# A change to a kernel

A Trainium2 kernel in Tile. Each change is traced through the code before it is run; then its result is given, and at the end why.

## The inputs

From the reference program:

~~~python
D_MODEL = 1024
BATCH = 1
SEQ = 256
DEPTH = 1
HEAD_DIM = 64
N_HEADS_FOX = 8
N_HEADS_MOBA = 8
FOX_WIDTH = N_HEADS_FOX * HEAD_DIM
MOBA_WIDTH = N_HEADS_MOBA * HEAD_DIM
MIX_WIDTH = FOX_WIDTH + MOBA_WIDTH
IN_WIDTH = 3 * FOX_WIDTH + 3 * MOBA_WIDTH + N_HEADS_FOX
Q_BLOCK = 128
MOBA_BLOCK = 256
MOBA_TOPK = 3
MOBA_Q_CHUNK = 64
NUM_BUCKETS = 32
MAX_DISTANCE = 128
N_EXPERTS = 32
TOP_K = 4
D_EXPERT = D_MODEL
SWIGLU_LIMIT = 7.0
SWIGLU_ALPHA = 1.702
EXPERT_ROW_BLOCK = 128
RMS_EPS = 1e-6
D_FF = 2816
F_GROUPS = 4
F_GROUP_CH = 128
F_WIDTH = F_GROUPS * F_GROUP_CH
DA_HEADS = 4
DA_HEAD_DIM = 64
DA_V_DIM = 2 * DA_HEAD_DIM
QK_WIDTH = DA_HEADS * 2 * DA_HEAD_DIM
V_WIDTH = DA_HEADS * DA_V_DIM
GATE_WIDTH = 2 * D_MODEL
IN_WIDTH_2 = F_WIDTH + 2 * QK_WIDTH + V_WIDTH + GATE_WIDTH
REL_BUCKETS = 32
REL_MAX_DIST = 128
NORM_EPS = 1e-6
SUBLN_EPS = 1e-5
_drawn_inputs = setup_inputs
def setup_inputs(seed=0):
    out = dict(first_inputs(seed))
    for name, value in second_inputs(seed + 1).items():
        if name != "x":
            out[name + "_2"] = value
    return out
def setup_inputs(seed=0):
    import zlib
    import numpy as np
    out = dict(_drawn_inputs(seed))
    spreads = {}
    factors = {'g_post_ffn': 3.39,
     'b_router': 2.841,
     'b_gate_up': 8.0,
     'b_down': 8.0,
     'ffn1_norm_2': 6.884,
     'mix_norm_2': 4.402,
     'lambda_q2_2': 37.52,
     'lambda_k2_2': 200.0,
     'subln_g_2': 179.325,
     'ffn2_norm_2': 29.562,
     'final_norm_2': 22.516,
     'rel_bias_2': 7.101,
     'lambda_k1_2': 4.118}
    for name, (base, spread) in spreads.items():
        noise = np.random.default_rng([zlib.crc32(name.encode()), seed]).standard_normal(out[name].shape)
        drawn = base * np.exp(spread * noise) if base else spread * noise
        out[name] = jnp.asarray(drawn.astype(out[name].dtype))
    for name, factor in factors.items():
        out[name] = (out[name] * factor).astype(out[name].dtype)
    return out
~~~

## The kernel

This version passes the check below. Parts that the changes do not touch are left out, as marked.

~~~python
import numpy as np
from contextlib import ExitStack
import concourse.bass as bass
import concourse.tile as tile
from concourse import mybir
import concourse._compat as _compat
def _quiet(msg, *args, **kwargs):
    pass
_compat.warn_once_per_call_stack = _quiet
_compat.log.warn_once_per_call_stack = _quiet
try:
    bass.log.warn_once_per_call_stack = _quiet
# ... lines 13 to 16 left out
BF = mybir.dt.bfloat16
I32 = mybir.dt.int32
U8 = mybir.dt.uint8
AF = mybir.ActivationFunctionType
OP = mybir.AluOpType
ET = mybir.EngineType
PSUM = bass.MemoryType.PSUM
AX = mybir.AxisListType
T, D, KD = 256, 1024, 8
NE, SL = 32, 64
FF, NFF = 2816, 22
RING = 6
NEG = -1.0e30
BIG = 1.0e6
_V = {}
_n = 0
# ... lines 33 to 39 stand in the diff
def _consts():
    p = np.arange(128)
    ident = np.eye(128)
    ones = np.ones((128, 128))
    iota = np.tile(np.arange(64), 2)[None, :] + np.zeros((128, 1))
    sel3 = np.zeros((128, 32))
    for j in range(3):
        sel3[32 * j:32 * j + 32] = np.eye(32)
    sel4 = np.zeros((128, 8))
    for g in range(4):
        sel4[32 * g:32 * g + 8] = np.eye(8)
    c1 = np.concatenate([ident, ones, iota, sel3, sel4], axis=1).astype(np.float32)
    mask = np.where(np.arange(256)[None, :] <= 128 + p[:, None], 0.0, NEG)
    q = np.arange(256)[None, :]
    tri = np.concatenate([p[:, None] <= q, (128 + p[:, None]) <= q], axis=1)
# ... lines 55 to 65 left out
    bucket = np.where(d < 16, d, 15 + sum((d >= t).astype(int) for t in thr))
    oh = np.zeros((128, 384))
    oh[bucket, np.arange(384)] = 1.0
    c2 = np.concatenate([mask, tri, strict, sel16, ab, np.eye(128)[::-1], oh], axis=1).astype(np.float32)
# ... lines 70 to 75 left out
    f = np.concatenate([cs[:128], cs[128:], ss[:128], ss[128:], cc, sc], axis=1)
    return c1, c2, np.ascontiguousarray(f.astype(np.float32))
BID_THR = [1, 2, 3, 4, 5, 6, 7, 8, 12, 16, 23, 32, 46, 64, 91]
OVERFLOW_IFS = True
def build(tc, A, out, dbg=None):
# ... lines 81 to 83 left out
    ctx.enter_context(tc.manual_schedule())
    keep = ctx.enter_context(tc.tile_pool(name="keep", bufs=1))
    rings = []
    def open_ring(n):
        cm = tc.tile_pool(name=f"ring{len(rings)}", bufs=1, reuse_waits="tile")
        rings.append({"pool": cm.__enter__(), "cm": cm, "slots": [None] * n})
    def close_ring():
        rings.pop()["cm"].__exit__(None, None, None)
    open_ring(4)
    open_ring(RING - 4)
    dram = ctx.enter_context(tc.tile_pool(name="scratch", bufs=1, space=bass.MemoryType.DRAM))
# ... lines 95 to 97 left out
    xT = keep.tile([128, KD, T], F32, name="xT")
    vecs = keep.tile([128, NVEC], F32, name="vecs")
    c1 = keep.tile([128, 424], F32, name="c1")
    nc.sync.dma_start(vecs, A["vecs"])
    nc.sync.dma_start(c1, A["c1"])
    ident, ones, iota, sel3 = c1[:, 0:128], c1[:, 128:256], c1[:, 256:384], c1[:, 384:416]
    sel4 = c1[:, 416:424]
    def V(name, j=None):
        a, b = _V[name]
        return vecs[:, a:b] if j is None else vecs[:, a + j:a + j + 1]
    plan = []
    def add(key, src, cols=4096, parts=128):
        plan.append((key, src, cols, parts))
    for j in (0, 2):
        add(("ada", j), A["ada"][j])
    add(("win", 0), A["win"][0])
    for j in (1, 3):
        add(("ada", j), A["ada"][j])
    for j in (1, 2):
        add(("win", j), A["win"][j])
        if j == 1:
            add(("small",), None)
            add(("bexp",), A["bexp"], 3072, 96)
    for j in (3, 5):
        add(("win", j), A["win"][j])
    for j in range(4, 12):
        add(("ada", j), A["ada"][j])
        if j == 6:
            add(("win", 4), A["win"][4])
    for j in range(2):
        add(("wout", j), A["wout"][j])
    for e in range(NE):
        for j in range(4):
            add(("gu", e, j), A["w_gate_up"][e, 256 * j:256 * j + 256, :].rearrange("(k p) f -> p k f", p=128))
        for j in range(2):
            add(("dn", e, j), A["w_down"][e, 512 * j:512 * j + 512, :].rearrange("(k p) f -> p k f", p=128))
    def plan_ffn(n):
        for c in range(11):
            add((n, "gu", c), A[n + "_gu"][c])
            if c % 2 == 0:
                k0 = 2 * c
                nk = min(4, NFF - k0)
                add((n, "dn", c // 2), A[n + "_wd"][128 * k0:128 * (k0 + nk), :].rearrange("(k p) f -> p k f", p=128),
                    1024 * nk)
    plan_ffn("ffn1")
    for j in (1, 2, 3, 0):
        add(("win2", j), A["win2"][j])
    for j in (4, 5, 6, 7):
        add(("win2", j), A["win2"][j])
    add(("wf",), A["wf"])
    add(("wa",), A["wa"])
    for j in range(2):
        add(("wout2", j), A["wout2"][j])
    plan_ffn("ffn2")
    index = {it[0]: i for i, it in enumerate(plan)}
    tiles = {}
# ... lines 154 to 159 stand in the diff
            key, src, cols, parts = plan[i]
            if src is None:
                state["small"]()
# ... lines 163 to 169 stand in the diff
            _, r, n = min(free)
            rings[r]["slots"][n] = i
            t = rings[r]["pool"].tile([128, 4096], F32, name=f"ring{n}")
            dst = t[0:parts, 0:cols]
            if len(src.shape) == 3:
                dst = dst.rearrange("p (k f) -> p k f", k=src.shape[1])
            nc.sync.dma_start(dst, src)
            tiles[i] = t
            state["issued"] += 1
    def chunk(key):
        return tiles[index[key]]
    def release(key):
        i = index[key]
# ... lines 183 to 185 left out
    def split(pool, src, shape, tag, bufs, pattern=None):
        hi = pool.tile(shape, F32R, name=tag + "h", bufs=bufs)
        lo = pool.tile(shape, F32R, name=tag + "l", bufs=bufs)
# ... lines 189 to 191 left out
    class Stream:
        def __init__(self, pool, pieces, bufs):
            self.pool, self.pieces, self.bufs = pool, pieces, bufs
            self.made, self.used, self.t = 0, 0, {}
        def _make(self, n):
            while self.made < min(n, len(self.pieces)):
                key, view, last = self.pieces[self.made]
                if key and index[key] not in tiles:
# ... lines 200 to 205 left out
                if len(src.shape) == 3:
                    dh = hi[:, :].rearrange("p (k n) -> p k n", k=src.shape[1])
                    dl = lo[:, :].rearrange("p (k n) -> p k n", k=src.shape[1])
# ... lines 209 to 212 left out
                self.t[self.made] = (hi, lo)
                self.made += 1
# ... lines 215 to 220 left out
    def cols(key, kk=KD, tiles_=4):
# ... lines 222 to 249 left out
    pa = fa.enter_context(tc.tile_pool(name="pa", bufs=1, side="right"))
    ps = fa.enter_context(tc.tile_pool(name="psa", bufs=2, space=PSUM))
# ... lines 252 to 256 left out
    wr = keep.tile([128, KD, NE], F32, name="wr")
    wf = pa.tile([128, KD, 128], F32, name="vb")
    nc.gpsimd.memset(wf, 0.0)
    nc.sync.dma_start(xT, A["xT"])
    def small():
        for i in range(2):
            nc.sync.dma_start(wf[:, :, 8 * i:8 * i + 8], A["win_f"])
        nc.sync.dma_start(c2, A["c2"][:, 0:1036])
        nc.sync.dma_start(oh, A["c2"][0:32, 1036:1420])
        nc.sync.dma_start(rb, A["rel_bias"])
        nc.sync.dma_start(wr, A["w_router"].rearrange("(k p) e -> p k e", p=128))
# ... lines 268 to 283 left out
    rs = rstd_of(pa, pss, D, 1e-6, lambda: pa.tile([128, T], F32, name="sq", bufs=3))
# ... lines 285 to 287 left out
    mod = keep.tile([128, 48], F32, name="mod")
    pieces = cols(("win", 0))
    pieces = pieces[0::2] + pieces[1::2] + cols(("win", 1))
# ... lines 291 to 293 left out
    pq_ = cols(("win", 3))
    for j in range(4):
        pieces += pq_[2 * j:2 * j + 2] + pv_[2 * j:2 * j + 2]
    pieces += cols(("win", 4))
# ... lines 298 to 339 left out
    gm = keep.tile([128, KD], F32, name="gm")
# ... lines 341 to 358 left out
    def gain(name, sc0, g):
        a = keep.tile([128, KD], F32, name=name)
        nc.vector.scalar_tensor_tensor(a, mod[:, sc0:sc0 + 8], 1.0, V(g), op0=OP.add, op1=OP.mult)
        return a
    biasM = keep.tile([128, 8, T], F32, name="bias8")
    def moba_table():
# ... lines 365 to 371 left out
        nc.sync.dma_start(biasM, bass.AP(tensor=tap.tensor, offset=tap.offset, ap=[[1, 128], [384, 8], [1, T]]))
# ... lines 373 to 399 left out
    bg = keep.tile([128, 3072], BF, name="bg")
    rest = {}
    def expert_bias(i):
# ... lines 403 to 407 left out
        if i < 8:
            nc.scalar.activation(bg[0:96, s[0]], b[0:96, s[0]], AF.Copy)
            nc.gpsimd.tensor_tensor(r[0][0:64], b[0:64, s[0]], bg[0:64, s[0]], op=OP.subtract)
        if 1 <= i < 9:
            nc.scalar.activation(bg[0:64, s[1]], r[1][0:64], AF.Copy)
            nc.gpsimd.tensor_tensor(r[1][0:32], r[1][0:32], bg[0:32, s[1]], op=OP.subtract)
        if i >= 2:
            nc.vector.tensor_copy(bg[0:32, s[2]], r[2][0:32])
# ... lines 416 to 435 left out
    az = pa.tile([16, T], F32, name="sq", bufs=3)
# ... lines 437 to 440 left out
    nc.vector.scalar_tensor_tensor(az, z, -1.0, z, op0=OP.mult, op1=OP.max)
    nc.scalar.activation(az, az, AF.Exp, scale=-1.0)
    nc.vector.tensor_scalar(az, az, 1.0, None, op0=OP.add)
    nc.scalar.activation(az, az, AF.Ln)
    nc.vector.scalar_tensor_tensor(z, z, 0.0, az, op0=OP.min, op1=OP.subtract)
    def cum_of(hd):
        cum[hd] = pa.tile([16, T], F32, name="cumS", bufs=2)
        nc.gpsimd.tensor_scalar(cum[hd], cum["A"], sel16[0:16, hd:hd + 1], None, op0=OP.mult)
    def forget_a():
        p = ps.tile([128, 2, 16], F32, name="sc", bufs=2)
        for tt in range(2):
            nc.tensor.transpose(p[:, tt], z[:, 128 * tt:128 * tt + 128], ident[0:16, 0:16])
        nc.vector.tensor_copy(lfT, p)
    def forget_b():
        pc = ps.tile([16, T], F32, name="sc", bufs=2)
        for tt in range(2):
            nc.tensor.matmul(pc, lhsT=lfT[:, tt], rhs=tri[:, T * tt:T * tt + T], start=(tt == 0), stop=(tt == 1))
        cum["A"] = pa.tile([16, T], F32, name="z")
        nc.vector.tensor_scalar(cum["A"], pc, ab[0:16, 0:1], ab[0:16, 1:2], op0=OP.mult, op1=OP.add)
# ... lines 460 to 469 left out
    for tt, p in enumerate(proj_tok(ws, [ps.tile([128, 512], F32, name="mm") for _ in range(2)], hh, hl, between)):
# ... lines 471 to 474 left out
    def scores(h):
# ... lines 476 to 492 left out
        nm = pa.tile([128, 2], F32, name="nm", bufs=2)
        sm = pa.tile([128, 2], F32, name="sm", bufs=4)
        b = mask if fox else biasM[:, hd]
        for i, (c0, c1_, b0) in enumerate(((0, 128, 128), (128, 384, 0))):
            nc.vector.tensor_tensor_reduce(out=s[:, c0:c1_], in0=p[:, c0:c1_], in1=b[:, b0:256], scale=-1.0,
                                           scalar=3.0e38, op0=OP.add, op1=OP.min, accum_out=nm[:, i:i + 1])
            nc.scalar.activation(s[:, c0:c1_], s[:, c0:c1_], AF.Exp, bias=nm[:, i:i + 1], scale=-1.0,
                                 accum_out=sm[:, i:i + 1])
# ... lines 501 to 585 left out
    gtm = keep.tile([128, KD], F32, name="gtm")
    gtf = keep.tile([128, KD], F32, name="gtf")
# ... lines 588 to 624 left out
    rs = rstd_of(pa, pss, D, 1e-6, lambda: pa.tile([128, T], F32, name="sq", bufs=3))
# ... lines 626 to 631 left out
    shb = pa.tile([128, D], F32, name="vb")
# ... lines 633 to 646 left out
        for tt in range(2):
# ... lines 648 to 659 left out
    for tt in range(2):
# ... lines 661 to 665 left out
    for tt in range(2):
# ... lines 667 to 671 left out
    nc.vector.tensor_scalar(rv, psq, 1.0 / D, 1e-6, op0=OP.mult, op1=OP.add)
# ... lines 673 to 677 left out
    posm = keep.tile([128, 2, NE], F32, name="posm")
    gate = keep.tile([128, 2, NE], F32, name="gate")
    cnt = keep.tile([1, NE + 1], I32, name="cnt")
    lgk = keep.tile([128, KD, NE], F32, name="wr")
    lg, mk = lgk[:, 0:2], lgk[:, 2:4]
    for tt in range(2):
# ... lines 684 to 686 left out
    nm2 = keep.tile([128, 2], F32, name="nm2")
    gs = keep.tile([128, 2], F32, name="gs")
    for tt in range(2):
# ... lines 690 to 694 left out
    h2t = keep.tile([128, 2, D], F32, name="bias8")
    todo = []
    for tt in range(2):
        for c in range(2):
            o = h2t[:, tt, 512 * c:512 * c + 512]
            sh = shb[:, 512 * c:512 * c + 512]
            if c:
                nc.scalar.activation(o, pt_[c, tt], AF.Copy, scale=rs2[:, tt:tt + 1])
                nc.gpsimd.tensor_add(o, o, sh)
            else:
                todo.append((o, pt_[c, tt], rs2[:, tt:tt + 1], sh))
    nc.vector.scalar_tensor_tensor(*todo[0], op0=OP.mult, op1=OP.add)
    pp = ps.tile([128, 2, NE], F32, name="sc", bufs=2)
    nc.tensor.matmul(pp[:, 0], lhsT=strict, rhs=mk[:, 0], start=True, stop=True, skip_group_check=True)
    nc.tensor.matmul(pp[:, 1], lhsT=ones, rhs=mk[:, 0], start=True, stop=False, skip_group_check=True)
    nc.tensor.matmul(pp[:, 1], lhsT=strict, rhs=mk[:, 1], start=False, stop=True, skip_group_check=True)
    pcnt = ps.tile([1, NE], F32, name="sc", bufs=2)
    for tt in range(2):
# ... lines 713 to 718 stand in the diff
    nc.vector.tensor_reduce(cnt[:, NE:NE + 1], pcnt, axis=AX.X, op=OP.max)
    dump("posm", posm)
    fa.close()
# ... lines 722 to 727 stand in the diff
    big = ExitStack()
    pacc = big.enter_context(tc.tile_pool(name="pacc", bufs=1, space=PSUM, side="right", reuse_waits="tile"))
# ... lines 730 to 750 stand in the diff
    def gather(S):
        p = ps.tile([128, 512], F32, name="rot", bufs=2)
        for tt in range(2):
            for h in range(2):
                nc.tensor.matmul(p[64 * h:64 * h + 64], lhsT=S[:, tt], rhs=h2t[:, tt, 512 * h:512 * h + 512],
                                 start=(tt == 0), stop=(tt == 1), skip_group_check=True)
        x = pe.tile([128, 512], F32, name="glu", bufs=1)
# ... lines 758 to 764 stand in the diff
            nc.tensor.transpose(p[:, 128 * tt:128 * tt + 128], Sg[:, tt], ident)
        s = pe.tile([128, T], F32, name="SgT" + ("z" if r else ""), bufs=1)
# ... lines 767 to 773 stand in the diff
        pg = ps.tile([128, 512], F32, name="h", bufs=2)
        pl_ = ps.tile([128, 512], F32, name="h", bufs=2)
        lse = sel[0:96, e:e + 1].to_broadcast([96, SL])
        for j in range(4):
            w = None if r else chunk(("gu", e, j)).rearrange("p (k f) -> p k f", k=2)
            for i, p in enumerate((pg, pl_)):
                if j == 0:
                    for hf in range(2):
                        c = 1024 * i + 512 * hf
                        nc.tensor.matmul(p[64 * hf:64 * hf + 64], lhsT=lse, rhs=bg[0:96, c:c + 512], start=True,
                                         stop=False, skip_group_check=True)
                for kk in range(2):
                    k = 2 * j + kk
                    if r:
                        wk = again(A["w_gate_up"][e, 128 * k:128 * k + 128, 1024 * i:1024 * i + 1024])
                    else:
                        wk = w[:, kk, 1024 * i:1024 * i + 1024]
                    x = xe[:, k % 4, 64 * (k // 4):64 * (k // 4) + 64]
                    for hf in range(2):
                        nc.tensor.matmul(p[64 * hf:64 * hf + 64], lhsT=x, rhs=wk[:, 512 * hf:512 * hf + 512],
                                         start=False, stop=(k == KD - 1), skip_group_check=True)
            if hook:
                hook(j)
        g = pe.tile([128, 512], F32, name="glu", bufs=1)
        nc.vector.tensor_scalar(g, pg, 7.0, None, op0=OP.min)
        s = pe.tile([128, 512], F32, name="sig", bufs=1)
        nc.scalar.activation(s, g, AF.Sigmoid, scale=1.702)
        l = pe.tile([128, 512], F32, name="yz" if r else "lin", bufs=1)
        nc.vector.tensor_scalar(l, pl_, 7.0, -7.0, op0=OP.min, op1=OP.max)
        nc.vector.scalar_tensor_tensor(l, l, 1.0, g, op0=OP.add, op1=OP.mult)
        nc.vector.tensor_mul(l, l, s)
        return l
    def actT(a, t=None):
        p = ps.tile([128, 4, 128], F32, name="rot", bufs=2)
        for j in range(4):
            nc.tensor.transpose(p[:, j], a[:, 128 * j:128 * j + 128], ident)
        if t is None:
            t = pe.tile([128, 4, 128], F32, name="aT", bufs=1)
        nc.scalar.activation(t, p, AF.Copy)
        return t
    def down(e, at, r=0):
        py = ps.tile([128, 512], F32, name="h", bufs=2)
        lse = sel[0:96, e:e + 1].to_broadcast([96, SL])
        for oh_ in range(2):
            c = 2048 + 512 * oh_
            nc.tensor.matmul(py[64 * oh_:64 * oh_ + 64], lhsT=lse, rhs=bg[0:96, c:c + 512], start=True, stop=False,
                             skip_group_check=True)
        for c in range(2):
            w = None if r else chunk(("dn", e, c)).rearrange("p (k f) -> p k f", k=4)
            for j in range(4):
                if r:
                    wk = again(A["w_down"][e, 512 * c + 128 * j:512 * c + 128 * j + 128, :])
# ... lines 826 to 835 left out
        if e % 2 == 0:
            pair["y"] = pe.tile([128, D], F32, name="y", bufs=1)
        o = 64 * (e % 2)
        nc.scalar.activation(pair["y"][o:o + 64, 0:512], py[0:64], AF.Copy)
        nc.vector.tensor_copy(pair["y"][o:o + 64, 512:1024], py[64:128])
    pair = {}
    def combine2(s):
        y = pair["y"]
# ... lines 844 to 851 left out
    def slots_q(e, n, shape, tag, g=None):
        po = pe.tile([128, 2], F32, name="poz", bufs=1)
        nc.vector.tensor_scalar(po, posm[:, :, e], -64.0, None, op0=OP.add)
        S = pe.tile(shape, F32, name=tag, bufs=1)
        for tt in range(2):
            nc.vector.tensor_scalar(S[:, tt, 0:32 * n].rearrange("p (g s) -> p g s", g=n),
                                    iota[:, None, 0:32].to_broadcast([128, n, 32]), po[:, tt:tt + 1],
                                    None if g is None else gate[:, tt, e:e + 1], op0=OP.is_equal,
                                    **({} if g is None else {"op1": OP.mult}))
        return S
    def gather_q(e, xe, p):
        S = slots_q(e, 1, [128, 2, SL], "Sz")
        for tt in range(2):
            for g in range(4):
                nc.tensor.matmul(p[32 * g:32 * g + 32, 0], lhsT=S[:, tt, 0:32], rhs=h2t[:, tt, T * g:T * g + T],
# ... lines 867 to 871 left out
        nc.scalar.activation(xe, p[:, 1], AF.Copy)
    def gate_up_q(e, xe, p, ks):
        lse = sel[0:96, e:e + 1].to_broadcast([96, 32])
        for k in ks:
            w = chunk(("gu", e, max(k, 0) // 2)).rearrange("p (k f) -> p k f", k=2)
            for g in range(4):
                c = slice(512 * g, 512 * g + 512)
                if k < 0:
                    nc.tensor.matmul(p[32 * g:32 * g + 32], lhsT=lse, rhs=bg[0:96, c], start=True, stop=False,
                                     skip_group_check=True)
                else:
                    x = 128 * (k % 2) + 32 * (k // 2)
                    nc.tensor.matmul(p[32 * g:32 * g + 32], lhsT=xe[:, x:x + 32], rhs=w[:, k % 2, c], start=False,
# ... lines 885 to 893 left out
    def down_q(e, l):
# ... lines 895 to 897 left out
        at = pe.tile([128, 4, 64], F32, name="aTq")
# ... lines 899 to 901 left out
        lse = sel[0:96, e:e + 1].to_broadcast([96, 32])
        for o in range(2):
            nc.tensor.matmul(p[64 * o:64 * o + 32], lhsT=lse, rhs=bg[0:96, 2048 + 512 * o:2560 + 512 * o], start=True,
                             stop=False, skip_group_check=True)
        for j in range(4):
            for o in range(2):
                for c in range(2):
                    w = chunk(("dn", e, c)).rearrange("p (k f) -> p k f", k=4)
                    g = 64 * o + 32 * c
                    nc.tensor.matmul(p[g:g + 32], lhsT=at[:, j, 32 * c:32 * c + 32],
                                     rhs=w[:, j, 512 * o:512 * o + 512], start=(c == 1 and j == 0), stop=(j == 3),
                                     skip_group_check=True)
        y = pe.tile([128, 512], F32, name="yz", bufs=1)
# ... lines 915 to 927 stand in the diff
                ti = pe.tile([128, D], I32, name="y", bufs=1)[:, 0:shape[1]]
                nc.vector.tensor_scalar(ti, t, by, None, op0=op)
# ... lines 930 to 936 stand in the diff
            return hi, lo
        kh, kl = hl(pk, [128, T], "pk")
        qh, ql = hl(pq, [128, 2], "pq")
        rel = pe.tile([128, 2, T], F32, name="glu", bufs=1)
        for a in range(2):
            r1 = pe.tile([128, D], F32, name="y", bufs=1)[:, 0:T]
# ... lines 943 to 958 stand in the diff
            if b == 0:
                nc.vector.tensor_copy(bias2[:, h], val[:, :, None].to_broadcast([128, 2, T]))
            else:
                nc.vector.copy_predicated(bias2[:, h], m, val[:, :, None].to_broadcast([128, 2, T]))
    steps = [lambda i=i: bucket_step(i) for i in range(5)] + [lambda b=b: bias_step(b) for b in range(32)]
    def by_half(p):
        return p[0::2] + p[1::2]
    def ffn_pieces(n):
        gu_, dn_ = [], []
        for t in range(NFF):
            gu_.append([((n, "gu", t // 2), lambda c, t=t, i=i, h=h: c.rearrange("p (k n) -> p k n", k=KD)[
                :, 4 * h:4 * h + 4, 256 * i + 128 * (t % 2):256 * i + 128 * (t % 2) + 128],
                t % 2 == 1 and i == 1 and h == 1) for i in range(2) for h in range(2)])
            dn_.append([((n, "dn", t // 4), lambda c, t=t, h=h: c[:, 1024 * (t % 4) + 512 * h:
# ... lines 973 to 979 left out
    pieces = ffn_pieces("ffn1") + by_half(cols(("win2", 1))) + cols(("win2", 2)) + krows(("win2", 3), KD) \
        + krows(("win2", 0), KD)
    for j in (4, 5, 6, 7):
        pieces += cols(("win2", j))
    for j in range(KD):
        pieces += [cols(("wf",), 4, KD)[j], cols(("wa",), 4, KD)[j]]
    pieces += by_half(cols(("wout2", 0))) + cols(("wout2", 1)) + ffn_pieces("ffn2")
    def gates():
        for tt in range(2):
            nc.scalar.activation(gate[:, tt], lg[:, tt], AF.Exp, bias=nm2[:, tt:tt + 1])
            nc.vector.scalar_tensor_tensor(gate[:, tt], gate[:, tt], 1.0, mk[:, tt], op0=OP.mult, op1=OP.mult,
                                           accum_out=gs[:, tt:tt + 1])
        nc.vector.reciprocal(gs, gs)
# ... lines 993 to 1008 stand in the diff
            ws = Stream(pws, pieces, 8)
        nxt = slots(e + 1, 0, Sg) if e + 1 < NE else None
        v = nc.values_load(cnt[0:1, e:e + 1], engines=[ET.PE, ET.Activation, ET.DVE], min_val=0, max_val=T,
                           skip_runtime_bounds_check_because="a count of at most 256 tokens")
        xq = pe.tile([128, T], F32, name="xq")
        lq = pe.tile([64, 512], F32, name="lq")
        ahead = {}
        def further(ks):
            with tc.If(v > SL):
                if ks[0] < 0:
                    gather_q(e, xq, ahead["gq"])
                gate_up_q(e, xq, ahead["pq"], ks)
                if ks[-1] == KD - 1:
                    act_q(ahead["pq"], lq)
        def hook(j):
            if j == 1 and nxt and e:
                ahead["x"] = gather(nxt[0])
            if j == 2 and nxt and e:
                ahead["xe"] = gatherT(ahead["x"])
            if j == (2 if e else 0):
                ahead["gq"] = ps.tile([128, 2, T], F32, name="rot", bufs=2)
                ahead["pq"] = ps.tile([128, 512], F32, name="rot", bufs=2)
            if e and j == 2:
                further(range(-1, 6))
                for c in range(3):
                    release(("gu", e, c))
            if e == 0 and j < 3:
                further(range(-1 if j == 0 else 2 * j, 2 * j + 2))
                release(("gu", e, j))
        a = gate_up(e, xe, 0, hook)
        further(range(6, 8))
        release(("gu", e, 3))
        if e == 0:
            ahead["x"] = gather(nxt[0])
        xe = ahead.get("xe")
        if pend is not None:
            combine2(pend)
            pend = None
        if e % 2:
            pend = sgT(Sg)
        at = actT(a)
        if e == 0:
            xe = gatherT(ahead["x"])
        down(e, at)
        with tc.If(v > SL):
            combine(*down_q(e, lq))
        for j in range(2):
            release(("dn", e, j))
# ... lines 1057 to 1063 stand in the diff
    v = nc.values_load(cnt[0:1, NE:NE + 1], engines=full, min_val=0, max_val=T, skip_runtime_bounds_check_because=why)
    with tc.If(v > 32 + SL):
        for e in range(NE):
            v = nc.values_load(cnt[0:1, e:e + 1], engines=full, min_val=0, max_val=T,
                               skip_runtime_bounds_check_because=why)
            with ExitStack() as st:
# ... lines 1070 to 1076 stand in the diff
    sums = []
    for k in range(KD):
        nc.tensor.matmul(acc[k], lhsT=pair["y"][:, 128 * k:128 * k + 128], rhs=pend, start=False, stop=True,
                         skip_group_check=True)
        if k % 2:
            sq = pe.tile([128, 2, T], F32, name="xe", bufs=2)
            nc.scalar.activation(sq, acc2[k // 2], AF.Square)
            if k > 1:
                nc.vector.tensor_add(sq, sq, sums)
            sums = sq
    for i in range(2):
        nc.tensor.matmul(pss, lhsT=ones, rhs=sums[:, i], start=(i == 0), stop=(i == 1), skip_group_check=True)
    ws.ahead()
    rs_y = keep.tile([128, KD, T], F32, name="bias8")[:, 0]
    v = pe.tile([128, 512], F32, name="lin", bufs=1)[:, 0:T]
    nc.vector.tensor_scalar(v, pss, 1.0 / D, 1e-6, op0=OP.mult, op1=OP.add)
# ... lines 1093 to 1095 left out
    fm.close()
    fb = ExitStack()
    pb2 = fb.enter_context(tc.tile_pool(name="pb2", bufs=1, side="right", reuse_waits="tile"))
    pg = fb.enter_context(tc.tile_pool(name="pg", bufs=1, space=PSUM, reuse_waits="tile"))
    def begin(xh, xl, g, make_x, add):
# ... lines 1101 to 1142 left out
        r = rstd_of(pb2, pss, D, 1e-6)
# ... lines 1144 to 1148 left out
    def ffn(n, g, make_x, add):
        nonlocal pf_now
        fx = ExitStack()
        pf_now = pf_ = fx.enter_context(tc.tile_pool(name="pf" + n, bufs=1, side="right", reuse_waits="tile"))
        xhl = rings[1]["pool"].tile([128, 4096], F32R, name="ring0")
# ... lines 1154 to 1156 left out
        pd = big.enter_context(tc.tile_pool(name="pd" + n, bufs=1, space=PSUM, side="right",
                                            reuse_waits="tile"))
# ... lines 1159 to 1173 left out
        def dn(ts):
# ... lines 1175 to 1185 left out
        for t in range(2):
            evac(t, first[t])
        for t in range(2, NFF):
            gu(t)
            dn([t - 2])
        dn([NFF - 2, NFF - 1])
        fx.close()
        return pd
    def mixer(make_x):
        fx = ExitStack()
        pmx = fx.enter_context(tc.tile_pool(name="pmx", bufs=1, side="right", reuse_waits="tile"))
        xh = pb2.tile([128, KD, T], F32R, name="big_h")
        xl = pb2.tile([128, KD, T], F32R, name="big_l")
# ... lines 1199 to 1211 stand in the diff
        nc.vector.tensor_scalar(nlam, nlam, -1.0, None, op0=OP.mult)
        sub = pmx.tile([128, 1], F32, name="sub")
        nc.vector.tensor_scalar(sub, V("subln_g_2"), 1.0 - (0.8 - 0.6), None, op0=OP.mult)
        held = [rings[1]["pool"].tile([128, 4096], F32, name=f"ring{i}") for i in range(2)]
# ... lines 1216 to 1223 stand in the diff
            evac(p)
        def ptok(dst):
            p = [pg.tile([128, 512], F32, name="gu", bufs=3) for _ in range(2)]
            for tt, p in enumerate(proj_tok(ws, p, xh, xl)):
                nc.scalar.activation(dst[:, tt], p, AF.Copy, scale=rt[:, tt:tt + 1])
        for j in range(4):
            nc.vector.scalar_tensor_tensor(q2[:, j], first[j // 2][:, j % 2], 0.125, r, op0=OP.mult, op1=OP.mult)
        att = {}
        def sc2(h, qt):
            pr = []
            sm = pmx.tile([128, 2], F32, name="sm2", bufs=3)
            nm = pmx.tile([128, 2], F32, name="nm2", bufs=3)
            pps = [ps_.tile([128, T], F32, name="sc", bufs=2) for _ in range(2)]
# ... lines 1237 to 1239 left out
            for m in range(2):
                s = pmx.tile([128, T], F32, name="s2", bufs=5)
                nc.vector.tensor_tensor_reduce(out=s, in0=pps[m], in1=bias2[:, h, qt], scale=-1.0, scalar=3.0e38,
                                               op0=OP.add, op1=OP.min, accum_out=nm[:, m:m + 1])
                nc.scalar.activation(s, s, AF.Exp, bias=nm[:, m:m + 1], scale=-1.0, accum_out=sm[:, m:m + 1])
# ... lines 1245 to 1250 left out
        o8 = keep.tile([128, KD, T], F32R, name="bias8")
# ... lines 1252 to 1254 left out
            p = ps_.tile([128, 2, T], F32, name="at", bufs=1)
# ... lines 1256 to 1261 left out
        def pb(h):
            at = at_.pop(h)
            po = ps_.tile([128, T], F32, name="ot", bufs=1)
            for kt in range(2):
                nc.tensor.matmul(po, lhsT=v2[:, kt, 128 * h:128 * h + 128], rhs=at[:, kt], start=(kt == 0),
                                 stop=(kt == 1), skip_group_check=True)
            sq = pb2.tile([128, 2, T], F32, name="sq", bufs=2)[:, 0]
            nc.scalar.activation(sq, po, AF.Square)
            o = pmx.tile([128, T], F32, name="o", bufs=2)
            nc.vector.tensor_scalar(o, po, sub, None, op0=OP.mult)
            o_[h] = (o, sq)
        def pc(h):
            o, sq = o_.pop(h)
            po = pg.tile([128, T], F32, name="ss", bufs=1)
            nc.tensor.matmul(po, lhsT=ones, rhs=sq, start=True, stop=True, skip_group_check=True)
            ro = rstd_of(pmx, po, 128, 1e-5)
# ... lines 1278 to 1282 left out
        def fa(g):
            c = dft
            p = ps_.tile([128, 2, T], F32, name="at", bufs=1)
# ... lines 1286 to 1292 left out
        def fb(g):
            c, v = dft, at_.pop(g)
            po = ps_.tile([128, T], F32, name="ot", bufs=1)
            for i in range(2):
                nc.tensor.matmul(po, lhsT=c[:, 1024 + 128 * i:1152 + 128 * i], rhs=v[:, i], start=(i == 0),
                                 stop=(i == 1), skip_group_check=True)
            nc.scalar.activation(yh[:, g], po, AF.Copy)
            nc.vector.tensor_tensor(yl[:, g], po, yh[:, g].bitcast(F32), op=OP.subtract)
        def k_tile2(j):
            pt(lambda p: nc.vector.tensor_mul(k2[:, j], p, r))
        def gate(j):
            side, nt = j // 8, j % 8
            pt(lambda p: nc.vector.tensor_mul(sig[:, nt, side], p, r))
# ... lines 1306 to 1313 left out
        prt = ps_.tile([128, 2, T], F32, name="at", bufs=1)
        for tt in range(2):
# ... lines 1316 to 1323 left out
        steps = [[(pb, 0), (sc2, 2, 0)], [(pa, 1), (pc, 0)], [(pb, 1), (sc2, 2, 1)], [(pc, 1), (sc2, 3, 0)],
                 [(pa, 2)], [(pb, 2), (sc2, 3, 1)], [(pc, 2)], [(pa, 3)], [(pb, 3)], [(pc, 3)],
                 [(fa, 0)], [(fb, 0)], [(fa, 1)], [(fb, 1), (fa, 2)], [(fb, 2), (fa, 3)], [(fb, 3)]]
        for j in range(16):
            for f, *a in steps[j]:
# ... lines 1329 to 1364 left out
    po = {}
    def out_proj(k):
        if k == 0:
            pp = [pg.tile([128, 2, T], F32, name="gu", bufs=3) for _ in range(2)]
            for t in range(4):
                po[t] = pp[t // 2][:, t % 2]
                wh, wl = ws.get()
                for i in range(4):
                    s = slice(128 * i, 128 * i + 128)
                    mm3(po[t], wh[:, s], wl[:, s], gh[:, i], gl[:, i], i == 0 and t % 2 == 0, False)
                ws.ahead()
        if k < 4:
            wh, wl = ws.get()
            for i in range(4):
                s = slice(128 * i, 128 * i + 128)
                mm3(po[k], wh[:, s], wl[:, s], gh[:, 4 + i], gl[:, 4 + i], False, i == 3)
            ws.ahead()
        else:
            po[k] = pg.tile([128, 2, T], F32, name="gu", bufs=3)[:, 0]
            proj_tile(ws, po[k], gh, gl)
        nc.vector.tensor_add(xT[:, k], po[k], xT[:, k])
# ... lines 1386 to 1402 left out
    rs = rstd_of(pb2, pss, D, 1e-6, lambda: pb2.tile([128, 2, T], F32, name="sq", bufs=2)[:, 0])
# ... lines 1404 to 1409 left out
    close_ring()
    close_ring()
    ctx.close()
def _colchunks(w, n=512):
    K, N = w.shape
    return np.ascontiguousarray(w.reshape(K // 128, 128, N // n, n).transpose(2, 1, 0, 3)).reshape(
        N // n, 128, K // 128 * n)
def _perpart(v):
    return np.ascontiguousarray(v.reshape(-1, 128).T)
def _rows(v):
    return np.broadcast_to(v.reshape(1, -1), (128, v.size))
def _layout(inp):
    f = {k: np.asarray(v) for k, v in inp.items()}
    a = {}
    a["xT"] = np.ascontiguousarray(f["x"][0].T.reshape(KD, 128, T).transpose(1, 0, 2))
    cols = {n: _perpart(f[n].reshape(-1)) for n in
            ("c", "b_ada", "g_pre_mix", "g_post_mix", "g_pre_ffn", "g_post_ffn", "ffn1_norm_2", "mix_norm_2",
             "ffn2_norm_2", "final_norm_2", "subln_g_2")}
    bf = f["b_forget"].reshape(-1)
# ... lines 1429 to 1436 stand in the diff
    w_in = f["w_in"][0]
    a["win"] = _colchunks(np.ascontiguousarray(w_in[:, :3072]))
    a["win_f"] = np.ascontiguousarray(w_in[:, 3072:].reshape(KD, 128, 8).transpose(1, 0, 2))
    a["wout"] = _colchunks(f["w_out"][0])
    a["rel_bias"] = np.ascontiguousarray(f["rel_bias"])
    a["w_router"] = np.ascontiguousarray(f["w_router"][0])
    b = np.concatenate([f["b_gate_up"][0], f["b_down"][0]], axis=1)
    a["bexp"] = np.ascontiguousarray(np.concatenate([b, b, b], axis=0))
    a["w_gate_up"] = np.ascontiguousarray(f["w_gate_up"][0])
    a["w_down"] = np.ascontiguousarray(f["w_down"][0])
    a["pos"] = np.ascontiguousarray(f["positions_2"].reshape(-1))
    for n in ("ffn1", "ffn2"):
        g = f[n + "_wg_2"][0].reshape(D, 11, 1, 256)
        u = f[n + "_wu_2"][0].reshape(D, 11, 1, 256)
        a[n + "_gu"] = _colchunks(np.concatenate([g, u], axis=2).reshape(D, 2 * FF))
        a[n + "_wd"] = np.ascontiguousarray(f[n + "_wd_2"][0])
    a["win2"] = _colchunks(f["w_in_2"][0])
    for n, s in (("wf", "w_fourier_out_2"), ("wa", "w_attn_out_2")):
        a[n] = np.ascontiguousarray(f[s][0].reshape(4, 128, 1024).transpose(1, 0, 2)).reshape(128, 4096)
    a["wout2"] = _colchunks(f["w_out_2"][0])
    return a
def kernel(**inputs):
# ... lines 1459 to 1462 left out
    args = {n[3:]: nc.dram_tensor(n, v.shape, mybir.dt.from_np(v.dtype), kind="ExternalInput").ap()
# ... lines 1464 to 1469 left out
    return np.ascontiguousarray(got.reshape(D, T).T).reshape(1, T, D)
~~~

## The check

Each version is built for the chip and then run in the instruction-level simulator with its race detector on. The run must end, and the outputs must be finite and agree with the reference within bounds. A version can fail by a data race, a semaphore race, a deadlock, NaN or inf, wrong values, a read of memory that it has not written, or a refusal by the build. The simulator fills memory that was never written with NaN and refuses most reads of bytes that still belong to an earlier tile. Tile gives a tile its slot at its first write; tiles of one tag take their slots in the order in which the code first writes them, while other ready work may be reordered; a deadlock over slots is found when the kernel is built.

## Change 1, to the kernel above

~~~diff
--- before.py
+++ after.py
@@ -33,7 +33,7 @@
 for _name, _w in (("c", 8), ("b_ada", 48), ("g_pre_mix", 8), ("g_post_mix", 8), ("g_pre_ffn", 8),
                   ("g_post_ffn", 8), ("ffn1_norm_2", 8), ("mix_norm_2", 8), ("ffn2_norm_2", 8),
                   ("final_norm_2", 8), ("subln_g_2", 1), ("b_forget", 1), ("b_router", 32),
-                  ("rel_bias_2", 128), ("lam", 256)):
+                  ("rel_bias_2", 128)):
     _V[_name] = (_n, _n + _w)
     _n += _w
 NVEC = _n
@@ -154,6 +154,7 @@
     state = {"issued": 0, "done": {}}
     first2 = index["ffn1", "gu", 0]
     last_e = index["gu", NE - 1, 0]
+    second_e = index["dn", 1, 0]
     def fill():
         while state["issued"] < len(plan):
             i = state["issued"]
@@ -163,7 +164,7 @@
                 state["issued"] += 1
                 continue
             free = [(state["done"].get(c, 0) if c is not None else -1, r, n)
-                    for r, rg in enumerate(rings[:1] if i >= first2 else rings[:2] if i >= last_e else rings)
+                    for r, rg in enumerate(rings[:1 if i >= first2 else 2 if i >= last_e else 3 if i >= second_e else 4])
                     for n, c in enumerate(rg["slots"]) if c is None or c in state["done"]]
             if not free:
                 return
@@ -713,6 +714,9 @@
         nc.tensor.matmul(pcnt, lhsT=ones[:, 0:1], rhs=mk[:, tt], start=(tt == 0), stop=(tt == 1))
     nc.vector.tensor_scalar(posm, mk, -BIG, BIG, op0=OP.mult, op1=OP.add)
     nc.vector.tensor_tensor(posm, posm, pp, op=OP.add)
+    S0 = lgk[:, 4:8].rearrange("p (a b) e -> p a (b e)", a=2)
+    for tt in range(2):
+        nc.vector.tensor_scalar(S0[:, tt], iota[:, 0:SL], posm[:, tt, 0:1], None, op0=OP.is_equal)
     nc.vector.scalar_tensor_tensor(*todo[1], op0=OP.mult, op1=OP.add)
     dump("h2t", h2t)
     nc.vector.tensor_copy(cnt[:, 0:NE], pcnt)
@@ -722,6 +726,7 @@
     keep2 = ctx.enter_context(tc.tile_pool(name="keep2", bufs=1, side="right", reuse_waits="tile"))
     fm = ExitStack()
     open_ring(2)
+    open_ring(1)
     fill()
     pe = fm.enter_context(tc.tile_pool(name="pe", bufs=1, side="right", reuse_waits="tile"))
     ps = fm.enter_context(tc.tile_pool(name="pse", bufs=1, space=PSUM, reuse_waits="tile"))
@@ -730,21 +735,19 @@
     acc2 = [pacc.tile([128, 2, T], F32, name=f"acc{i}") for i in range(4)]
     acc = [acc2[k // 2][:, k % 2] for k in range(KD)]
     sel = pe.tile([128, NE], BF, name="sel")
-    def slots(e, r, pair=None, hook=None):
+    def slots(e, r, pair=None, S=None):
         z, nb = ("z", 1) if r else ("", 2)
         po = posm[:, :, e]
         if r:
             po = pe.tile([128, 2], F32, name="poz")
             nc.vector.tensor_scalar(po, posm[:, :, e], float(-(32 + SL * r)), None, op0=OP.add)
-        S = pe.tile([128, 2, SL], F32, name="S" + z, bufs=nb)
+        made, S = S, pe.tile([128, 2, SL], F32, name="S" + z, bufs=nb) if S is None else S
         if r or e % 2 == 0:
             pair = pe.tile([128, 2, 128], F32, name="Sg" + z, bufs=nb)
         c = slice(0, 128) if r else slice(SL * (e % 2), SL * (e % 2) + SL)
         for tt in range(2):
-            nc.vector.tensor_scalar(S[:, tt], iota[:, 0:SL], po[:, tt:tt + 1], None, op0=OP.is_equal)
-        if hook:
-            hook()
-        for tt in range(2):
+            if made is None:
+                nc.vector.tensor_scalar(S[:, tt], iota[:, 0:SL], po[:, tt:tt + 1], None, op0=OP.is_equal)
             nc.vector.tensor_scalar(pair[:, tt, c], iota[:, c], po[:, tt:tt + 1], gate[:, tt, e:e + 1],
                                     op0=OP.is_equal, op1=OP.mult)
         return S, pair
@@ -758,7 +761,7 @@
         nc.scalar.activation(x, p, AF.Copy)
         return x
     def gatherT(x, r=0):
-        return actT(x, pe.tile([128, 4, 128], F32, name="xe" + ("z" if r else ""), bufs=1 if r else 2))
+        return actT(x, pl8.tile([128, 4, 128], F32, name="xez") if r else pe.tile([128, 4, 128], F32, name="xe", bufs=2))
     def sgT(Sg, r=0):
         p = ps.tile([128, T], F32, name="rot", bufs=2)
         for tt in range(2):
@@ -767,7 +770,7 @@
         nc.scalar.activation(s, p, AF.Copy)
         return s
     def again(src):
-        w = pe.tile([128, D], F32, name="wz", bufs=1)
+        w = pl8.tile([128, D], F32, name="wz", bufs=1)
         nc.sync.dma_start(w, src)
         return w
     def gate_up(e, xe, r=0, hook=None):
@@ -915,13 +918,13 @@
         nc.scalar.activation(y, p, AF.Copy)
         return y, st
     bias2 = keep2.tile([128, 4, 2, T], F32, name="bias2")
-    pk = pe.tile([128, 512], I32, name="aT", bufs=1)[:, 0:T]
-    pq = pe.tile([128, 2], I32, name="pq")
-    nc.gpsimd.dma_start(pk, bass.AP(tensor=A["pos"].tensor, offset=A["pos"].offset, ap=[[0, 128], [1, T]]))
-    nc.gpsimd.dma_start(pq, A["pos"].rearrange("(a p) -> p a", p=128))
-    bucket = pe.tile([128, 2, T], BF, name="bucket")
     bscr = {}
     def buckets():
+        pk = pl8.tile([128, T], I32, name="pk")
+        pq = pl8.tile([128, 2], I32, name="pq")
+        nc.gpsimd.dma_start(pk, bass.AP(tensor=A["pos"].tensor, offset=A["pos"].offset, ap=[[0, 128], [1, T]]))
+        nc.gpsimd.dma_start(pq, A["pos"].rearrange("(a p) -> p a", p=128))
+        bscr["b"] = bucket = pl8.tile([128, 2, T], BF, name="bucket")
         def hl(t, shape, nm):
             parts = []
             for i, (op, by) in enumerate(((OP.arith_shift_right, 12), (OP.bitwise_and, 4095))):
@@ -930,7 +933,7 @@
                 if nm == "pk":
                     tf = pe.tile([128, 512], F32, name=("sig", "lin")[i], bufs=1)[:, 0:T]
                 else:
-                    tf = pe.tile(shape, F32, name=nm + str(i))
+                    tf = pl8.tile(shape, F32, name=nm + str(i))
                 nc.vector.tensor_copy(tf, ti)
                 parts.append(tf)
             hi, lo = parts
@@ -943,16 +946,16 @@
             nc.vector.tensor_scalar(r1, kh, qh[:, a:a + 1], 4096.0, op0=OP.subtract, op1=OP.mult)
             nc.vector.tensor_scalar(rel[:, a], kl, ql[:, a:a + 1], None, op0=OP.subtract)
             nc.vector.tensor_add(rel[:, a], rel[:, a], r1)
-        n = pe.tile([128, 2, T], F32, name="nrel")
+        n = pl8.tile([128, 2, T], F32, name="nrel")
         nc.vector.scalar_tensor_tensor(n, rel, -1.0, rel, op0=OP.mult, op1=OP.max)
         nc.vector.tensor_scalar(bucket, rel, 0.0, 16.0, op0=OP.is_gt, op1=OP.mult)
         bscr["n"] = n
     def bucket_step(i):
         for th in BID_THR[3 * i:3 * i + 3]:
-            nc.vector.scalar_tensor_tensor(bucket, bscr["n"], float(th), bucket, op0=OP.is_ge, op1=OP.add)
+            nc.vector.scalar_tensor_tensor(bscr["b"], bscr["n"], float(th), bscr["b"], op0=OP.is_ge, op1=OP.add)
     def bias_step(b):
-        m = pe.tile([128, 2, T], U8, name="bm", bufs=1)
-        nc.vector.tensor_scalar(m, bucket, float(b), None, op0=OP.is_equal)
+        m = pl8.tile([128, 2, T], U8, name="bm", bufs=1)
+        nc.vector.tensor_scalar(m, bscr["b"], float(b), None, op0=OP.is_equal)
         for h in range(4):
             t0 = _V["rel_bias_2"][0] + 4 * b + h
             val = vecs[:, t0:t0 + 1]
@@ -993,16 +996,20 @@
         for tt in range(2):
             nc.vector.tensor_scalar(gate[:, tt], gate[:, tt], gs[:, tt:tt + 1], None, op0=OP.mult)
         dump("gate", gate)
-    S, Sg = slots(0, 0, None, gates)
-    x = gather(S)
+    x = gather(S0)
+    gates()
+    S, Sg = slots(0, 0, None, S0)
     xe = gatherT(x)
     nc.vector.tensor_copy(sel, sel3)
     for i in range(4):
         nc.vector.memset(acc2[i], 0.0)
-    buckets()
     pend = None
     fw = ExitStack()
     for e in range(NE):
+        if e == 2:
+            close_ring()
+            pl8 = fm.enter_context(tc.tile_pool(name="pl8", bufs=1, side="right", reuse_waits="tile"))
+            buckets()
         if e == NE - 1:
             close_ring()
             pws = fw.enter_context(tc.tile_pool(name="pws", bufs=1, reuse_waits="tile"))
@@ -1057,7 +1064,7 @@
         if nxt:
             Sg = nxt[1]
         for _ in range(2):
-            if steps:
+            if steps and e >= 2:
                 steps.pop(0)()
     full = [ET.PE, ET.Activation, ET.DVE, ET.SP]
     why = "a count of at most 256 tokens"
@@ -1070,7 +1077,7 @@
                 for r in range(1, 4):
                     st.enter_context(tc.If(v > 32 + SL * r))
                     S, Sz = slots(e, r)
-                    az = actT(gate_up(e, gatherT(gather(S), r), r), pe.tile([128, 4, 128], F32, name="aTz"))
+                    az = actT(gate_up(e, gatherT(gather(S), r), r), pl8.tile([128, 4, 128], F32, name="aTz"))
                     combine(down(e, az, r), sgT(Sz, r))
     nc.scalar.preload_act_table_set(LNEXP)
     pss = ps.tile([128, T], F32, name="rot", bufs=2)
@@ -1199,13 +1206,15 @@
         first, r = begin(xh, xl, "mix_norm_2", make_x, True)
         big.close()
         ps_ = big.enter_context(tc.tile_pool(name="psm", bufs=2, space=PSUM, side="right", reuse_waits="tile"))
+        dft = keep.tile([128, 1536], F32, name="bg")
+        dft, lam = dft[:, 0:1280], dft[:, 1280:1536]
+        nc.gpsimd.dma_start(lam, A["lam"])
+        nc.gpsimd.dma_start(dft, A["dft"])
         lm = pmx.tile([128, 2], F32, name="lm")
         lscr = pmx.tile([128, 64], F32, name="lscr")
-        l0 = _V["lam"][0]
         for i in range(2):
-            nc.vector.scalar_tensor_tensor(lscr, vecs[:, l0 + 128 * i:l0 + 128 * i + 64], 1.0,
-                                           vecs[:, l0 + 128 * i + 64:l0 + 128 * i + 128], op0=OP.mult, op1=OP.mult,
-                                           accum_out=lm[:, i:i + 1])
+            nc.vector.scalar_tensor_tensor(lscr, lam[:, 128 * i:128 * i + 64], 1.0, lam[:, 128 * i + 64:128 * i + 128],
+                                           op0=OP.mult, op1=OP.mult, accum_out=lm[:, i:i + 1])
         nc.scalar.activation(lm, lm, AF.Exp)
         nlam = pmx.tile([128, 1], F32, name="nlam")
         nc.vector.tensor_scalar(nlam, lm[:, 0:1], lm[:, 1:2], 0.2, op0=OP.subtract, op1=OP.add)
@@ -1216,8 +1225,6 @@
         q2, k2 = (held[0][:, i:i + 1024].rearrange("p (j t) -> p j t", j=4) for i in (0, 1024))
         v2, u2 = (held[0][:, i:i + 1024].rearrange("p (j t) -> p j t", j=2) for i in (2048, 3072))
         sig = held[1][:, :].rearrange("p (k i t) -> p k i t", k=KD, i=2)
-        dft = keep.tile([128, 1536], F32, name="bg")[:, 0:1280]
-        nc.gpsimd.dma_start(dft, A["dft"])
         def pt(evac):
             p = pg.tile([128, 2, T], F32, name="gu", bufs=3)[:, 0]
             proj_tile(ws, p, xh, xl)
@@ -1429,8 +1436,8 @@
     cols["b_forget"] = np.concatenate([bf, bf, np.zeros(112, np.float32)]).reshape(128, 1)
     for n in ("b_router", "rel_bias_2"):
         cols[n] = _rows(f[n])
-    cols["lam"] = _rows(np.concatenate([f[n].reshape(-1) for n in ("lambda_q1_2", "lambda_k1_2", "lambda_q2_2",
-                                                                  "lambda_k2_2")]))
+    a["lam"] = np.ascontiguousarray(_rows(np.concatenate([f[n].reshape(-1) for n in (
+        "lambda_q1_2", "lambda_k1_2", "lambda_q2_2", "lambda_k2_2")])))
     a["vecs"] = np.ascontiguousarray(np.concatenate([cols[n] for n in _V], axis=1))
     a["c1"], a["c2"], a["dft"] = _consts()
     a["ada"] = _colchunks(f["w_ada"][0])
~~~

### Trace

1. Hunks in order.
 - `_V` loses `lam` (256 columns), so `vecs` shrinks by 1024 B per partition.
 - `second_e` is added, and `fill` chooses among 1, 2, 3 or 4 rings.
 - `S0` is built in `lgk[:, 4:8]`.
 - `open_ring(1)` adds a fourth ring.
 - `slots` takes `S` in place of `hook`.
 - `xez`, `wz` and `aTz` move from `pe` to `pl8`.
 - `pk`, `pq`, `bucket`, `nrel` and `bm` move to `pl8`, and their DMAs move into `buckets()`.
 - The start order becomes `gather(S0)`, `gates()`, `slots(0, 0, None, S0)`.
 - `buckets()` moves from before the loop to the top of `e == 2`, after `close_ring()`.
 - Steps run only for `e >= 2`.
 - `lam` arrives by DMA into the tail of the `bg` tile.
 - `_layout` makes `a["lam"]`.

2. `lam`. The tile is `[128, 1536] F32` = 6144 B, the same as `[128, 3072] BF` under tag `bg`. `dft` is columns 0:1280 and `lam` is 1280:1536, which is 256 columns; `_rows` of four 64-vectors gives `[128, 256]`. Both are written by `nc.gpsimd.dma_start` before the first `lscr` read. The slices 0:64, 64:128, 128:192, 192:256 match the old `l0` offsets. Both readers are DVE ops on SBUF, which is legal.

3. `S0`. `lgk` is `[128, 8, 32]`; rows 4:8 hold 128 elements, and `(a b) e -> a (b e)` with a=2 gives `[128, 2, 64]`. `lg` takes rows 0:2 and `mk` takes 2:4, so nothing printed overlaps. `posm` has its final value from the `tensor_tensor` with `pp` one line above. This is a same-engine read after write, where the Trainium skill's Vector engine page says DRAIN alone does not make the value visible; Tile tracks the tile access and places the wait. `S0[:, tt]` as `lhsT` is 64 columns, as the old `S[:, tt]` was.

4. `slots` with `S`. `made, S = S, pe.tile(...) if S is None else S` parses as a pair, so `made` is the argument. For e=0, `made` is `S0`, the is_equal write is skipped, and `pair` columns 0:64 are written with `gate`. `gates()` now precedes the call, so `gate` is normalised first. For later e, `made` is None and `S` is written as before.

5. Rings. The sizes are 4, 2, 2, 1. Can a chunk still in use sit in the fourth ring when it closes at e=2? Only i < `second_e` = (dn,1,0) may enter it, so the last candidate is (gu,1,3), released in e=1 after `further(range(6, 8))`. At `NE - 1` the second `close_ring()` pops the two-slot ring, which matches the old count. Nothing later reads the closed slot.

6. `pl8` space. pk 1024, bucket 1024, nrel 2048, bm 512, xez 2048, wz 4096 and aTz 2048 make 12800 B, plus three small tiles; the freed ring slot is 16384 B. Before e=2 the peak moves by 16384 minus about 11.8 KB leaving `pe` and minus 1024 B of `vecs`, roughly +3.6 KB. The total cannot be formed, because other pool tiles are left out.

7. `buckets()` at e=2: which shared tags does it write? In `hl`, `ti = pe.tile([128, D], I32, name="y", bufs=1)[:, 0:shape[1]]`, and later `r1 = pe.tile([128, D], F32, name="y", bufs=1)[:, 0:T]`. It also takes `sig`, `lin` and `glu`, each with one buffer. Before the change these ran before any expert. Now the live tiles at that point must be listed.

8. Is a `y` tile live at the top of e=2?
 - e=0: `down` runs `pair["y"] = pe.tile([128, D], F32, name="y", bufs=1)` and writes rows 0:64.
 - e=1: `pend` is None, so no `combine2`; `if e % 2: pend = sgT(Sg)` sets it. `down` then writes rows 64:128 of the same `y`.
 - The end of e=1 has the `tc.If(v > SL)` block, whose `combine(*down_q(e, lq))` takes a `yz` tile, then the releases, `Sg = nxt[1]` and the gated steps. Nothing consumes `y`.
 - e=2: `close_ring()`, `pl8`, `buckets()`, then `gate_up`, `further`, and only after those `if pend is not None: combine2(pend)`, whose first line is `y = pair["y"]`.
 So `y` of experts 0 and 1 still has a reader ahead when `ti` asks for the same single slot.

9. Could the body of `combine2`, left out after its first line, not read `y`? The tail after the loop does the same job for the last pair with `lhsT=pair["y"][:, 128 * k:128 * k + 128], rhs=pend`, and `acc` has to receive every pair. The printed `y = pair["y"]` fixes which tile it is.

10. Can the slot be freed in time? Tile releases a tile only after all its accessors, `combine2`'s matmuls among them. `ti` is a DVE write at the top of e=2, and it needs that release. The order is manual, so DVE work written after `buckets()` stays behind `ti`. That work includes `nxt = slots(3, 0, Sg)`, whose `S` feeds `gather(nxt[0])` in `hook` at j=1 on PE. PE has that gather before `combine2(pend)`. The chain is: `ti` waits for `combine2`, which is behind `gather` on PE, which waits for `S` on DVE, which is behind `ti`. The cycle closes with no dependence on data.

11. Would the other tags matter? At e=2 the `glu`, `sig` and `lin` tiles of e=1 are fully consumed by its `actT` and DVE ops, so those would rotate cleanly. In a steady trip such as e=4, the new `y` is made in `down`, after `combine2`; that is why the original order was sound.

12. Remaining places. The 37 steps at two per trip from e=2 finish after 19 trips, before e=31. `bscr["b"]` is set before `bucket_step` reads it, and `pl8` exists before the overflow code uses it.

13. Ranking. The single `y` slot is asked for at e=2 while experts 0 and 1 still await `combine2`; this is certain on every schedule in this order. The forecast is a slot deadlock found at build. The lesser alternative is that the old tile is treated as given up, and `combine2`'s read of it is then refused.

Verdict before the run: it deadlocks (chance of passing: 4 in 100).

### Result

The version deadlocked.

~~~text
DeadlockException: Deadlock detected!
Tile y_2619 (needed by I-2620, InstTensorScalarPtr from kernel.py::932) is waiting for a slot of tag 'y' (without tag= or offset=, a tile's tag is its name) of pool 'pe' (bufs=1); all of that tag's slots are held by y_2328.
Tile ring0_2752 (needed by I-2753, InstDMACopy from kernel.py::177) is waiting for a slot of tag 'ring0' (without tag= or offset=, a tile's tag is its name) of pool 'ring1' (bufs=1); all of that tag's slots are held by ring0_2286.
If the tiles on a line above must be live at the same time, raise bufs= for their tag or give some of them another tag.
  line 1473, in kernel: with tile.TileContext(nc) as tc:
~~~

## Trying a fix

Steps 8 and 10 found this: y_2619 is `ti` at line 932, y_2328 the `pair["y"]` of experts 0 and 1. The `ring0` line likely follows from it. `ti` and `r1` need scratch outside tag `y`; `wz` in `pl8` is idle then.

~~~diff
--- before.py
+++ after.py
@@ -929,5 +929,5 @@
             parts = []
             for i, (op, by) in enumerate(((OP.arith_shift_right, 12), (OP.bitwise_and, 4095))):
-                ti = pe.tile([128, D], I32, name="y", bufs=1)[:, 0:shape[1]]
+                ti = pl8.tile([128, D], I32, name="wz", bufs=1)[:, 0:shape[1]]
                 nc.vector.tensor_scalar(ti, t, by, None, op0=op)
                 if nm == "pk":
@@ -943,5 +943,5 @@
         rel = pe.tile([128, 2, T], F32, name="glu", bufs=1)
         for a in range(2):
-            r1 = pe.tile([128, D], F32, name="y", bufs=1)[:, 0:T]
+            r1 = pl8.tile([128, D], F32, name="wz", bufs=1)[:, 0:T]
             nc.vector.tensor_scalar(r1, kh, qh[:, a:a + 1], 4096.0, op0=OP.subtract, op1=OP.mult)
             nc.vector.tensor_scalar(rel[:, a], kl, ql[:, a:a + 1], None, op0=OP.subtract)
~~~

The bucket scratch no longer asks for the slot that `combine2` still needs. Each `wz` tile is consumed by the next DVE operations, and `again` uses the tag only after the expert loop, so the slot rotates. `sig`, `lin` and `glu` are free at the top of trip 2. The tag keeps its 4096 B, so `pl8` stays near 12.9 KB. The main risk is the unchecked SBUF peak with the fourth ring open. Chance of passing: 82 in 100.

The patched version passed the check.

The pass confirms that moving `ti` and `r1` off tag `y` breaks the deadlock, and that the feared SBUF peak fits; the patched version was not run on a chip. The patch cures the fault and gives up no part of the change. The `ring0` wait went too, which fits its reading as a consequence. No run tested the `r1` line alone, and no further place needs mending.

## Why change 1 failed

A tag with one slot, as `bufs=1` gives tag `y` of `pe`, hands it to a new tile only when the old tile's last reader is past. A new tile whose first write stands, in its engine's order, ahead of work that this reader needs can therefore never be placed. In the passing kernel `buckets()` ran before the loop, when no pair tile existed, so its scratch could share the tag.

On a chip. The build stops while the instructions are being ordered, so no program exists and nothing reaches a chip.

The trace in hindsight. The deadlock was reached by the right cause. Step 8 decided it: it listed the live `y` tile at the top of e == 2 and found its reader still ahead. Step 10 supplied the cycle; the message confirms its first link, `ti` against the held `y`, but does not print the links through `gather` and `S`. The recounts hold: 12800 B in `pl8`, 37 steps in 19 trips, last fourth-ring candidate (gu,1,3). The result settles step 13's alternative: the old tile was not given up. Step 9 inferred the left-out body of `combine2`, and step 6 left the space total open; the patched version keeps the same sizes and builds.

To carry over. When a helper that borrows a single-buffer tag as scratch is moved, list which tile of that tag is live at the new place and whether its last reader is written before or after the helper's first write. Where it is written after, check whether anything that this reader needs, directly or through other engines, is queued behind that write.
